# A change to a kernel

A Trainium2 kernel in Tile. Each change is traced through the code before it is run; then its result is given, and at the end why.

## The inputs

From the reference program:

~~~python
D_MODEL = 1024
BATCH = 1
SEQ = 256
DEPTH = 1
RET_HEADS = 4
RET_V_DIM = D_MODEL // 2 // RET_HEADS
RET_QK_DIM = RET_V_DIM // 2
RET_CHUNK = 128
ATT_HEAD_DIM = 64
ATT_HEADS = D_MODEL // 2 // ATT_HEAD_DIM
DILATED_CONFIGS = ((128, 1), (512, 4), (2048, 16))
N_EXPERTS = 16
EC_CAPACITY_FACTOR = 2
D_FF_EXPERT = 2048
RET_QK_W = RET_HEADS * RET_QK_DIM
RET_V_W = RET_HEADS * RET_V_DIM
ATT_W = ATT_HEADS * ATT_HEAD_DIM
MIX_WIDTH = RET_V_W + ATT_W
IN_PROJ_WIDTH = 2 * RET_QK_W + 2 * RET_V_W + 3 * ATT_W
RMS_EPS = 1e-6
GN_EPS = 1e-5
MASK_VALUE = -1e30
DEPTH_2 = 2
POOL_GROUPS = 4
POOL_GROUP_DIM = 128
POOL_WIDTH = POOL_GROUPS * POOL_GROUP_DIM
POOL_WINDOWS = (2, 4, 8, 16)
LRU_HEADS = 10
LRU_HEAD_DIM = 128
LRU_WIDTH = LRU_HEADS * LRU_HEAD_DIM
CONV_WIDTH = 4
LRU_C = 8.0
D_FF = 2816
EPS = 1e-6
IN_WIDTH = POOL_WIDTH + 2 * LRU_WIDTH + 2 * D_MODEL
_drawn_inputs = setup_inputs
def setup_inputs(seed=0):
    out = dict(first_inputs(seed))
    for name, value in second_inputs(seed + 1).items():
        if name != "x":
            out[name + "_2"] = value
    return out
def setup_inputs(seed=0):
    import zlib
    import numpy as np
    out = dict(_drawn_inputs(seed))
    spreads = {}
    factors = {'g_pre_mix': 3.035,
     'g_post_ffn': 8.0,
     'norm_ffn1_2': 5.054,
     'norm_mix_2': 3.944,
     'pool_b_2': 51.052,
     'conv_b_2': 3.479,
     'lru_b_a_2': 49.927,
     'lru_b_x_2': 38.147,
     'norm_ffn2_2': 5.966,
     'final_norm_2': 8.734}
    for name, (base, spread) in spreads.items():
        noise = np.random.default_rng([zlib.crc32(name.encode()), seed]).standard_normal(out[name].shape)
        drawn = base * np.exp(spread * noise) if base else spread * noise
        out[name] = __import__('jax').numpy.asarray(drawn.astype(out[name].dtype))
    for name, factor in factors.items():
        out[name] = (out[name] * factor).astype(out[name].dtype)
    return out
~~~

## The kernel

This version passes the check below. Parts that the changes do not touch are left out, as marked.

~~~python
import math
from contextlib import ExitStack
import concourse.bass as bass
import concourse.tile as tile
from concourse import mybir
from concourse.masks import make_identity
F32 = mybir.dt.float32
F32R = mybir.dt.float32r
I32 = mybir.dt.int32
AF = mybir.ActivationFunctionType
OP = mybir.AluOpType
AX = mybir.AxisListType
PSUM = bass.MemoryType.PSUM
P = 128
# ... lines 15 to 23 stand in the diff
    return slice(t * P, (t + 1) * P)
class K:
    def __init__(s, ctx, tc):
        s.ctx, s.tc, s.nc = ctx, tc, tc.nc
        s.cp = ctx.enter_context(tc.tile_pool(name="const", bufs=1))
        s.ring = ctx.enter_context(tc.tile_pool(name="ring", bufs=RA))
        s.ringb = None
        s.after = s.behind = s.front = s.pin = None
        s.nunit = s.npiece = 0
        s.ps = ctx.enter_context(tc.tile_pool(name="ps", bufs=2, space=PSUM))
        s.ident = s.cp.tile([P, P], F32, name="ident")
        make_identity(tc.nc, s.ident)
        s.mhalf = s.cp.tile([P, 1], F32, name="mhalf")
# ... lines 37 to 53 stand in the diff
        return t
    def split(s, src, eng=None):
        shape = list(src.shape)
        n = math.prod(shape[1:])
        t = s.wp.tile([P, 2, n], F32R, tag="w", name="hl")
        if len(shape) == 3:
            t = t.rearrange("p i (a b) -> p i a b", a=shape[1])
        a = s.nc.scalar.activation(t[:, 0], src, AF.Copy)
        b = (eng or s.nc.vector).tensor_tensor(t[:, 1], src, t[:, 0].bitcast(F32), OP.subtract)
        if s.after:
            for i, j in zip((a, b), s.after):
                s.queue(i, j)
        s.parts = (a, b)
        return t[:, 0], t[:, 1]
    def queue(s, ins, behind):
        s.tc.add_manual_dep(ins.ins, behind.ins.name, mybir.DependencyInfo(mybir.DependencyClass.NoSync, mybir.DependencyReason.DATA))
    def mm3(s, out, st, mv, start, stop):
# ... lines 71 to 102 stand in the diff
        nc.vector.tensor_scalar(q, y, v, y, OP.mult, OP.mult)
        nc.vector.tensor_scalar(q, q, -0.5, 1.5, OP.mult, OP.add)
        return y, q
    def log1p(s, p, e, z, z2, q):
        V = s.nc.vector
# ... lines 108 to 118 left out
    def load_rows(s, group, eng):
        rows = s.pd.tile([P, P], F32, tag="rows", name="rows", bufs=2)
        r = 0
        for _, v in group:
            yield rows, eng.dma_start(rows[r:r + v.shape[0], :], v)
            r += v.shape[0]
    def cols(s, group, rows, name):
        nc = s.nc
        res = {}
        n = sum(v.shape[0] for _, v in group)
        pt = s.bank("tr")
        nc.tensor.transpose(pt[:, :n], rows[:n, :], s.ident[:n, :n])
# ... lines 131 to 133 left out
        for k, v in group:
            res[k] = c[:, r:r + v.shape[0]]
            r += v.shape[0]
        return res
    def consts(s):
        nc = s.nc
        V = nc.vector
# ... lines 141 to 166 left out
    def mod_bank(s, I, i):
        pt = s.bank("up")
        for u in range(4):
            w = s.unit(I["w_ada"][0, u * 256:(u + 1) * 256, i * D:(i + 1) * D].rearrange("(a p) n -> p a n", p=P))
            for a in range(2):
                for n in range(2):
                    r = 32 * (2 * a + n)
                    s.nc.tensor.matmul(pt[r:r + 32, :], s.cb[:, 2 * u + a, :], w[:, a, half(n)], start=u == 0, stop=u == 3)
# ... lines 175 to 177 left out
    def mod_cols(s, I, i):
        V = s.nc.vector
        m = s.mod_bank(I, i)
        tp = s.bank("tr", (4, P))
        for j in range(4):
            s.nc.tensor.transpose(tp[:, j, :], m[:, tok(j)], s.ident)
        mc = s.sm.tile([P, 2, 4], F32, tag="mc", name="mc", bufs=4)
        v = tp.rearrange("p j (a n r) -> p a n j r", a=2, n=2)[:, :, :, :, 0]
# ... lines 186 to 188 left out
    def pieces(s, src):
        sh = list(src.shape)
        if len(sh) == 3:
            m = 512 // sh[2]
            vs = [src[:, i:i + m, :] for i in range(0, sh[1], m)]
        else:
            vs = [src[:, i:i + 512] for i in range(0, sh[1], 512)]
        res = []
        for v in vs:
            t = s.wp.tile([P, 2, 512], F32R, tag="w", name="hl")
            if len(sh) == 3:
                t = t.rearrange("p i (a b) -> p i a b", a=v.shape[1])
            s.nc.scalar.activation(t[:, 0], v, AF.Copy)
            s.npiece += 1
            eng = s.nc.gpsimd if s.npiece % PM == 0 else s.nc.vector
            eng.tensor_tensor(t[:, 1], v, t[:, 0].bitcast(F32), OP.subtract)
            res.append((t[:, 0], t[:, 1]))
        return res
    def mod_row(s, I, i, acc, eng):
        s.nc.gpsimd.memset(acc, 0.0)
        eng.dma_start(acc[0:1, :], I["b_ada"][0:1, i * D:(i + 1) * D])
    def mod_unit(s, I, i, u, acc, first):
        w = s.unit(I["w_ada"][0, u * 256:(u + 1) * 256, i * D:(i + 1) * D].rearrange("(a p) n -> p a n", p=P))
        for a in range(2):
            c = s.sc[:, 2 * u + a:2 * u + a + 1]
            if first and u + a == 0:
                s.nc.vector.tensor_scalar(acc, w[:, a, :], c, None, OP.mult)
            else:
                s.nc.vector.scalar_tensor_tensor(acc, w[:, a, :], c, acc, OP.mult, OP.add)
    def mod_sum_cols(s, i, acc):
        pt = s.bank("acc", (KT, 2))
        for k in range(KT):
            s.nc.tensor.matmul(pt[:, k, :], acc[:, tok(k)], s.one[:, :2], start=True, stop=True)
# ... lines 222 to 224 left out
    def mod_sum_rows(s, acc, out):
        for n in range(2):
            pt = s.bank("acc")
            s.nc.tensor.matmul(pt, s.one, acc[:, half(n)], start=True, stop=True)
            s.nc.vector.tensor_tensor(out[:, half(n)], pt, out[:, half(n)], OP.mult)
# ... lines 230 to 236 stand in the diff
        for n in range(2):
            nc.vector.tensor_scalar(xn[:, half(n)], x[:, t, half(n)], y, q, OP.mult, OP.mult)
        return xn
    def residual(s, t, x, src, g, y):
        nc = s.nc
        p = s.pa.tile([P, D], F32, tag="xn", name="p", bufs=2)
        for n in range(2):
            nc.vector.tensor_tensor(p[:, half(n)], src[n], g[:, half(n)], OP.mult)
# ... lines 245 to 254 stand in the diff
        return out
    def first(s, I, mid):
        nc, tc = s.nc, s.tc
        V, A, G, T = nc.vector, nc.scalar, nc.gpsimd, nc.tensor
        pa, pd, pe, sm = s.pa, s.pd, s.pe, s.sm
        x = s.cp.tile([P, 2, D], F32, name="x")
        rows = s.rows
        for t in range(2):
            nc.sync.dma_start(x[:, t, :], I["x"][0, tok(t), :])
        group = [(n, rows(I[n])) for n in ("c", "g_pre_mix", "g_pre_ffn", "b_ada")]
        c0 = s.cols(group, [r for r, _ in s.load_rows(group, A)][0], "cols0")
        s.bada = c0["b_ada"]
        lg = sm.tile([P, 8], F32, name="lg", bufs=1)
        for i, n in enumerate(("ret_decay_fwd", "ret_decay_bwd")):
# ... lines 269 to 277 left out
        xn = [s.norm_rows(t, x) for t in range(2)]
        xT = []
        for k in range(0, KT, 2):
            pt = s.bank("acc", (2, S))
            for j in range(2):
                for t in range(2):
                    T.transpose(pt[:, j, tok(t)], xn[t][:, tok(k + j)], s.ident)
            xT.append(pt)
# ... lines 286 to 291 left out
        for k in range(KT):
            src = xT[k // 2][:, k % 2, :]
            A.activation(h[0][:, k, :S], src, AF.Identity, scale=am[:, k:k + 1])
            V.scalar_tensor_tensor(h[1][:, k, :S], src, am[:, k:k + 1], h[0][:, k, :S].bitcast(F32), OP.mult, OP.subtract)
# ... lines 296 to 299 left out
        unit = lambda c: s.unit(wv[:, :, c * S:(c + 1) * S])
        def chan(u, j, n):
            pt = s.bank("up")[:, :n]
            for q, w in enumerate(s.pieces(u[:, :, tok(j)])):
                for k in range(4):
                    kk = 4 * q + k
                    s.mm3(pt, (w[0][:, k, :], w[1][:, k, :]), (h[0][:, kk, :n], h[1][:, kk, :n]), kk == 0, kk == KT - 1)
            return pt
        us = {c: unit(c) for c in (10, 11, 6, 8)}
        for q, c in enumerate((10, 11)):
            pt = s.bank("up", (2, S))
            ws = s.pieces(us[c])
            for t in range(2):
                for k in range(KT):
                    w = ws[k // 2]
                    s.mm3(pt[:, t, :], (h[0][:, k, tok(t)], h[1][:, k, tok(t)]), (w[0][:, k % 2, :], w[1][:, k % 2, :]), k == 0, k == KT - 1)
            A.activation(av[:, :, q * S:(q + 1) * S], pt, AF.Copy)
# ... lines 317 to 327 left out
        for hd in range(4):
# ... lines 329 to 336 left out
        def shift(c):
# ... lines 338 to 344 left out
            tp = s.bank("tr", (2, P))
# ... lines 346 to 382 left out
        def att_b(p):
            for i in range(2):
                w = att[p][i]
                tp = s.bank("tr", (2, S))
# ... lines 387 to 400 left out
        mv = sm.tile([P, 8, 2], F32, name="mv", bufs=1)
        prs = {}
        def ret_a(p):
# ... lines 404 to 408 left out
            for i in range(2):
                pr = prs[2 * p + i] = s.tmp()
                V.tensor_tensor(pr, dk[:, 2 * p + i, :], pts[i].rearrange("p s t -> p (s t)"), OP.mult)
        def ret_v(hd, v):
            tp = s.bank("tr", (2, P))
# ... lines 414 to 416 left out
        def ret_b(hd):
            py = s.bank("acc", (2, P))
            pr = prs[hd].rearrange("p (s t) -> p s t", s=2)
# ... lines 420 to 500 left out
        acc = s.accs()
        def mmo(k, ws, first, last, ts=(0, 1)):
# ... lines 503 to 513 left out
        pt = s.bank("up", (16,))
        wrs = sm.tile([P, 16], F32, name="wrs", bufs=1)
        V.tensor_reduce(wrs, wr.rearrange("p k e -> p e k"), AX.X, OP.add)
        T.matmul(pt, one, wrs, start=True, stop=True)
# ... lines 518 to 529 left out
        ws = [s.pieces(wu[1][:, k, :]) for k in range(2)]
# ... lines 531 to 566 left out
        xs = [pa.tile([P, D], F32, tag="xn", name="xs", bufs=2) for t in range(2)]
        for n in range(2):
            for t in range(2):
                o = half(n)
                s.queue(A.activation(xs[t][:, o], x[:, t, o], AF.Identity, scale=y2[t]), s.exp)
                A.activation(xh[:, t, o], xs[t][:, o], AF.Copy)
                G.tensor_tensor(xl[:, t, o], xs[t][:, o], xh[:, t, o].bitcast(F32), OP.subtract)
# ... lines 574 to 583 left out
        pt = s.bank("tr")
        for t in range(2):
            T.transpose(pt[:, t * ne:(t + 1) * ne], ce[:, t * P:(t + 1) * P], s.ident[:ne, :ne])
# ... lines 587 to 590 left out
        for e in (slice(0, 1), slice(1, ne)):
# ... lines 592 to 597 left out
        def gather(k, n, pt, dst):
            for t in range(2):
                sl = sall[:, t, :n].rearrange("p e c -> p (e c)")
                T.matmul(pt, xh[:, t, tok(k)], sl, start=t == 0, stop=False)
                T.matmul(pt, xl[:, t, tok(k)], sl, start=False, stop=t == 1)
            s.xev = V.tensor_scalar(dst, pt, af[:, k:k + 1], bf[:, k:k + 1], OP.mult, OP.add)
        def gather0(k):
            gather(k, 1, s.bank("tr")[:, :32], x0[:, k, :])
        def gathers(k):
            gather(k, ne, s.bank("acc"), xe[k // 2][:, k % 2, :])
        gf = t4("ya", (D,))
        def later():
            row = pa.tile([P, D], F32, tag="xn", name="row", bufs=2)
            s.queue(nc.sync.dma_start(row[0:1, :], I["b_ada"][0:1, 5 * D:]), s.udma)
            s.queue(nc.sync.dma_start(row[32:33, :], I["g_post_ffn"]), s.udma)
            yield [flat(n)[:, t, :].bitcast(F32) for t, n in enumerate(("hh", "hl"))]
            for n in range(2):
                pt = s.bank("tr")
                T.matmul(pt, one[32:33, :], row[32:33, half(n)], start=True, stop=True)
                V.tensor_copy(gf[:, half(n)], pt)
                pt = s.bank("tr")
                T.matmul(pt, one, accm[5][:, half(n)], start=True, stop=False)
                T.matmul(pt, one[0:1, :], row[0:1, half(n)], start=False, stop=True)
                V.tensor_tensor(gf[:, half(n)], pt, gf[:, half(n)], OP.mult)
            yield
        def extra(pool, tag, n, **kw):
            def load(v):
                m = 2048 // n
                us = []
                for q in range(n):
                    u = pool.tile([P, m], F32, tag=tag, name="wx", **kw)
                    s.udma = nc.sync.dma_start(u, v[:, q * m:(q + 1) * m])
                    us += [u[:, g * 512:(g + 1) * 512] for g in range(m // 512)]
                return us
            return load
        more = [extra(pe, "dk", 1), extra(pe, "yg", 1), extra(s.wp, "w", 2), extra(s.wp, "w", 2), extra(pa, "xn", 2, bufs=2)]
# ... lines 634 to 649 stand in the diff
        return x, end
    def experts(s, I, x0, xe, gts, gather0, gathers, later, mid, more):
        nc = s.nc
        V, A, T = nc.vector, nc.scalar, nc.tensor
        pa = s.pa
        NE = gts.shape[2]
        for e in range(NE):
            ec = slice(e * 32, e * 32 + 32)
            gu = [s.bank("acc") for _ in range(2)]
            for k in range(KT):
# ... lines 660 to 665 left out
                for i, w in enumerate(("w_gate_e", "w_up_e")):
                    n = 2 * k + i - RA - RB
                    v = I[w][0, e, tok(k), :]
                    if e == 0 and 0 <= n < len(more):
                        u = more[n](v)
                    else:
                        u = s.unit(v)
                        u = [u[:, g * 512:(g + 1) * 512] for g in range(4)]
                    for g in range(4):
                        T.matmul(gu[i][32 * g:32 * g + 32, :], xk, u[g], start=k == 0, stop=k == KT - 1)
# ... lines 676 to 679 left out
            if e == 1:
                steps = later()
                ye = next(steps)
            elif e == 2:
                next(steps)
            elif e:
# ... lines 686 to 690 left out
            pt = s.bank("tr", (4, P))
            for j in range(4):
                T.transpose(pt[:, j, :], h[:, tok(j)], s.ident)
            ht = s.tmp().rearrange("p (j c) -> p j c", j=4)
# ... lines 695 to 703 stand in the diff
                a = V.tensor_copy(gr, gts[:, t, e:e + 1, :].to_broadcast([P, 4, 32]))
                if e == 0:
                    s.queue(a, s.xev)
                T.transpose(pt[:, tok(t)], gr.rearrange("p a b -> p (a b)"), s.ident)
            gT = s.sm.tile([P, S], F32, tag="gT", name="gT", bufs=2)
# ... lines 709 to 730 stand in the diff
                    T.matmul(pt, gT[:, tok(t)], pr[:, half(n)], start=True, stop=True)
                    if e == 0:
# ... lines 733 to 745 stand in the diff
    def work(s, tag, shape=(S,), dt=F32):
        bufs = {"a": 10, "e": 10, "v": 4, "th": 2, "uc": 5, "gw": 4, "t": 1, "ug": 1}[tag]
        return s.mp.tile([P, *shape], dt, tag=tag, name=tag, bufs=bufs)
    def hilo(s, src):
        hi, lo = s.work("a", dt=F32R), s.work("e", dt=F32R)
        s.nc.scalar.activation(hi, src, AF.Copy)
        s.nc.vector.tensor_tensor(lo, src, hi.bitcast(F32), OP.subtract)
# ... lines 753 to 779 stand in the diff
        stage.load(h)
# ... lines 781 to 816 stand in the diff
        nc.gpsimd.iota(ri, pattern=[[1, 16]], base=1, channel_multiplier=0)
        s.rc = s.cp.tile([P, 16], F32, name="rc")
        nc.vector.tensor_copy(s.rc, ri)
        nc.vector.reciprocal(s.rc, s.rc)
    def lru_consts(s, lam):
        nc = s.nc
        n = lam.shape[1]
        a, e, z, z2, p, q = [s.sm.tile([P, n], F32, name=f"lc{i}", bufs=1) for i in range(6)]
        V = nc.vector
# ... lines 826 to 836 left out
class FFN:
    def __init__(self, s, x, g, wup, wdn, late=False):
        self.late = late
        self.s, self.x, self.g, self.wdn = s, x, g, wdn
        self.F = wdn.shape[0]
        self.NC = self.F // S
        self.wv = wup.rearrange("(k p) f -> p k f", p=P)
    def units(self, c):
# ... lines 845 to 851 stand in the diff
        self.g0 = [(s.work("a", dt=F32R), s.work("e", dt=F32R)) for j in range(2)]
    def split0(self, q, behind=(), eng=None):
        s = self.s
        self.w0[q // 2].append(s.split(self.us[q // 2][:, 4 * (q % 2):4 * (q % 2) + 4, :], eng))
        for i, j in zip(s.parts, behind):
# ... lines 857 to 869 stand in the diff
        for j in range(2):
            g = self.g0[j]
            nc.scalar.activation(g[0][:, tok(t)], pt[:, j, :], AF.Copy)
            nc.vector.tensor_tensor(g[1][:, tok(t)], pt[:, j, :], g[0][:, tok(t)].bitcast(F32), OP.subtract)
    def up(self, c):
        s, nc = self.s, self.s.nc
        us = self.units(c)
        res = []
        for j in range(2):
# ... lines 879 to 884 stand in the diff
            res.append(s.hilo(sg))
        return res
    def dunit(self, c):
        u = self.s.unit(self.wdn[c * S:(c + 1) * S, :].rearrange("(j p) n -> p j n", p=P))
        return [self.s.split(u[:, j, :]) for j in range(2)]
    def run(self):
        s = self.s
        NC = self.NC
        self.acc = s.accs()
        prev = self.g0
        for c in range(1, NC):
            s.after = self.after if c == 1 else None
            gs = self.up(c)
            if c < NC - 1:
                w = self.dunit(c - 1)
                for j in range(2):
# ... lines 901 to 916 stand in the diff
        self.wv = w_in.rearrange("(k p) f -> p k f", p=P)
    def in_unit(self, o):
        return self.s.unit(self.wv[:, :, o:o + S])
    def load(self, h):
        s, V = self.s, self.s.nc.vector
        self.h = h
        self.w0 = [self.gw(c) for c in range(2)]
        self.hb = s.sm.tile([P, 2, self.H], F32, tag="hb", name="hb", bufs=1)
        V.tensor_scalar(self.hb[:, 0, :], self.ba, 0.5, None, OP.mult)
        V.tensor_scalar(self.hb[:, 1, :], self.bx, 0.5, None, OP.mult)
        m = s.hp.tile([P, 2, D], F32, tag="m", name="m")
        self.m = [m[:, t, :] for t in range(2)]
    def gw(self, c):
        u = self.in_unit(self.NPO + 2 * self.NLR + c * S)
# ... lines 931 to 941 stand in the diff
        return pt
    def pool_tile(self, u, j, gi):
        s = self.s
        V, A, G = s.nc.vector, s.nc.scalar, s.nc.gpsimd
        W = 2 << gi
        pt = self.proj(u, j)
        up = s.work("uc", (16 + S,))
        G.memset(up[:, 0:16], 0.0)
        A.activation(up[:, 16:], pt, AF.Copy)
        cur = up
        for b in range(gi + 1):
            nx = s.work("uc", (16 + S,))
            sh = 1 << b
            lo = 2 * sh - 1
            G.tensor_tensor(nx[:, lo:], cur[:, lo:], cur[:, lo - sh:16 + S - sh], OP.add)
            cur = nx
        po = s.work("v")
        G.tensor_tensor(po[:, :W], cur[:, 16:16 + W], s.rc[:, :W], OP.mult)
        G.tensor_tensor(po[:, :W], po[:, :W], up[:, 16:16 + W], OP.subtract)
        V.scalar_tensor_tensor(po[:, W:], cur[:, 16 + W:], 1.0 / W, up[:, 16 + W:], OP.mult, OP.subtract)
        self.po[gi] = po
    def pool_out(self, gi):
        s = self.s
        V, po = s.nc.vector, self.po[gi]
        pg = s.bank("tr")[:, :S]
        s.nc.tensor.matmul(pg, self.pwt[:, gi, :], po, start=True, stop=True)
        V.tensor_scalar(po, pg, self.pool_b[:, gi:gi + 1], self.pool_sc[:, gi:gi + 1], OP.add, OP.mult)
        return s.hilo(po)
    def lru_tile(self, u, j, hd):
        s = self.s
        pt = self.proj(u, j)
        uc = self.uc[hd] = s.work("uc", (16 + S,))
        s.nc.gpsimd.memset(uc[:, 12:16], 0.0)
        s.nc.scalar.activation(uc[:, 16:], pt, AF.Copy)
    def conv(self, hd):
        s = self.s
        V, A = s.nc.vector, s.nc.scalar
        c = self.uc[hd]
        col = lambda ap: ap[:, hd:hd + 1]
        v = s.work("v")
# ... lines 982 to 985 left out
    def gates(self, hd):
        s = self.s
        V, A, v = s.nc.vector, s.nc.scalar, self.v[hd]
        col = lambda ap: ap[:, hd:hd + 1]
        pg = s.bank("tr", (2, S))
        th = s.work("th", (2, S))
        for i in range(2):
            s.nc.tensor.matmul(pg[:, i, :], self.gwt[hd][:, i, :], v, start=True, stop=True)
        for i in range(2):
            A.activation(th[:, i, :], pg[:, i, :], AF.Tanh, scale=0.5, bias=self.hb[:, i, hd:hd + 1])
        tt = self.tall[:, hd, :]
        A.activation(tt, th[:, 0, :], AF.Tanh, scale=col(self.l2), bias=col(self.l2))
        aa = s.work("a")
        A.activation(aa, th[:, 0, :], AF.Exp, scale=col(self.l4), bias=col(self.l4))
        V.scalar_tensor_tensor(aa, aa, 1.0, tt, OP.add, OP.mult)
        V.tensor_scalar(aa, aa, -1.0, 1.0, OP.mult, OP.add)
        e = s.work("e")
# ... lines 1003 to 1005 left out
    def side(self, x):
        self.credit += x
        while self.credit >= 0.5 and self.todo:
            f, hd = self.todo[0]
            if self.uc[hd] is None:
# ... lines 1011 to 1014 left out
    def glog(self, c):
        s = self.s
        w = self.gw(c)
        pt = s.bank("up", (2, S))
        for t in range(2):
            s.rowmm(pt[:, t, :], t, self.h, w)
        return pt
    def run(self):
        s, nc, H = self.s, self.s.nc, self.H
        V, A, G = nc.vector, nc.scalar, nc.gpsimd
        m = self.m
        self.uc, self.L = [None] * H, [None] * H
        self.v, self.po = [None] * H, [None] * 4
        self.todo, self.credit = [(self.conv, 0)], 0.0
        for hd in range(H):
            self.todo += ([(self.conv, hd + 1)] if hd + 1 < H else []) + [(self.gates, hd)]
        self.tall = s.work("t", (H, S))
        ug = s.work("ug", (H, S))
        self.gwt = []
        pw = []
        for c in range(2):
            s.after = self.after if c == 0 else None
            u = self.in_unit(c * S)
            if c == 0:
                self.pwt = s.work("th", (4, P))
                nc.sync.dma_start(self.pwt, self.pool_w.rearrange("g c d -> c g d"))
            for j in range(2):
                self.pool_tile(u, j, 2 * c + j)
                if c == 1:
                    pw.append(self.pool_out(j))
        s.after = None
# ... lines 1046 to 1058 stand in the diff
                A.activation(ug[:, 2 * c + j, :], self.proj(u, j), AF.Copy)
                self.side(RATE)
            if c == 0:
                acc = s.accs()
                for b in range(2):
                    u = s.unit(self.w_pup[b * S:(b + 1) * S, :].rearrange("(j p) n -> p j n", p=P))
                    for j in range(2):
                        gi = 2 * b + j
                        s.tokmm(acc, pw[gi], s.split(u[:, j, :]), gi == 0, gi == 3)
                for t in range(2):
                    V.scalar_tensor_tensor(m[t][:, half(0)], m[t][:, half(0)], 1.0, acc[t][0], OP.add, OP.mult)
        self.side(100)
        for c in (2, 3):
            pt = self.glog(c)
            for t in range(2):
# ... lines 1074 to 1080 stand in the diff
        for hd in range(H):
            tt, aa, e = self.L[hd]
            V.tensor_tensor(e, tt, e, OP.mult)
            V.tensor_tensor_scan(tt, aa, e, 0.0, OP.mult, OP.add)
            V.tensor_tensor(tt, ug[:, hd, :], tt, OP.mult)
            yl.append(s.hilo(tt))
# ... lines 1087 to 1095 stand in the diff
                A.activation(yall[:, t, 2 * n:2 * n + 2, :].rearrange("p c f -> p (c f)"), acc[t][n], AF.Copy)
        out = s.accs()
        def merge(c):
            pt = self.glog(4 + c)
# ... lines 1100 to 1128 stand in the diff
        return end, upd
def launch(tc, I, out):
    nc = tc.nc
    with ExitStack() as ctx:
        s = K(ctx, tc)
        def rows(ap):
            if len(ap.shape) == 3:
                ap = ap.rearrange("a b c -> a (b c)")
            if len(ap.shape) == 2:
# ... lines 1138 to 1140 left out
        with ExitStack() as c1:
            s.wp = c1.enter_context(tc.tile_pool(name="wpa", bufs=4))
            s.pe = c1.enter_context(tc.tile_pool(name="pe", bufs=1))
            s.pd = c1.enter_context(tc.tile_pool(name="pd", bufs=1))
            s.ringb = c1.enter_context(tc.tile_pool(name="ringb", bufs=RB))
            s.sm = c1.enter_context(tc.tile_pool(name="small1", bufs=4))
            s.pa = c1.enter_context(tc.tile_pool(name="pa", bufs=1))
            cols = {}
            def consts():
# ... lines 1150 to 1153 left out
                for g in groups:
                    for r, a in s.load_rows(g, nc.sync):
                        s.queue(a, s.udma)
                        yield
                    crow.append(r)
                yield
                for i, g in enumerate(groups):
# ... lines 1161 to 1165 left out
            x, end = s.first(I, mid)
            end(0)()
            add = end(1)
            s.ringb = None
# ... lines 1170 to 1174 left out
        for l in range(2):
            stages += [
                FFN(s, x, W("norm_ffn1", l), W("ffn1_w_up", l), W("ffn1_w_down", l), l == 0),
                Mixer(s, x, W("norm_mix", l), W("w_in", l), W("pool_w", l), C("pool_b", 4, l), C("pool_scale", 4, l),
                      W("w_pool_up", l), C("conv_w", 40, l).rearrange("p (k h) -> p k h", k=4), C("conv_b", 10, l),
                      W("lru_w_a", l), C("lru_b_a", 10, l), W("lru_w_x", l), C("lru_b_x", 10, l), l2[:, l * 10:(l + 1) * 10],
# ... lines 1181 to 1187 stand in the diff
        fn = s.work("ug", (D,))
        nc.sync.dma_start(fn, s.bcast(I["final_norm_2"], D))
        s.tail_out(x, end, upd, fn, out)
_INS = ["x", "c", "w_ada", "b_ada", "g_pre_mix", "g_post_mix", "g_pre_ffn", "g_post_ffn", "w_in", "ret_decay_fwd",
# ... lines 1192 to 1195 left out
def kernel(**inputs):
# ... lines 1197 to 1201 left out
    for name in _INS:
        a = np.ascontiguousarray(inputs[name])
        arrays[f"in_{name}_dram"] = a
        aps[name] = nc.dram_tensor(f"in_{name}_dram", a.shape, mybir.dt.from_np(a.dtype), kind="ExternalInput").ap()
    out = nc.dram_tensor("out_0_dram", (1, S, D), F32, kind="ExternalOutput").ap()
# ... lines 1207 to 1210 left out
~~~

## The check

Each version is built for the chip and then run in the instruction-level simulator with its race detector on. The run must end, and the outputs must be finite and agree with the reference within bounds. A version can fail by a data race, a semaphore race, a deadlock, NaN or inf, wrong values, a read of memory that it has not written, or a refusal by the build. The simulator fills memory that was never written with NaN and refuses most reads of bytes that still belong to an earlier tile. Tile gives a tile its slot at its first write; tiles of one tag take their slots in the order in which the code first writes them, while other ready work may be reordered; a deadlock over slots is found when the kernel is built.

## Change 1, to the kernel above

~~~diff
--- before.py
+++ after.py
@@ -15,9 +15,10 @@
 D = 1024
 KT = 8
 S = 256
-RA, RB = 6, 5
+RA, RB = 5, 6
 RATE = 0.5
 PM = 4
+EA, EB = 6, 7
 def half(n):
     return slice(n * 512, (n + 1) * 512)
 def tok(t):
@@ -37,17 +38,20 @@
         s.nc.vector.memset(s.mhalf, -0.5)
     def unit(s, view, t=None):
         r = s.ring
-        if s.ringb is not None and s.nunit % (RA + RB) % 2:
+        if s.ringb is not None and s.nunit % (RA + RB) % 2 == (RA > RB):
             r = s.ringb
         if t is None:
             s.nunit += 1
             t = r.tile([P, 2048], F32, tag="w", name="w")
-        if len(view.shape) == 3:
+        if len(view.shape) == 4:
+            t = t.rearrange("p (a b c) -> p a b c", a=view.shape[1], b=view.shape[2])
+        elif len(view.shape) == 3:
             a, b = view.shape[1:]
             t = t[:, : a * b].rearrange("p (a b) -> p a b", a=a)
         else:
             t = t[:, : view.shape[1]]
-        s.udma = s.nc.sync.dma_start(t, view)
+        for i in range(view.shape[1]) if len(view.shape) == 4 else (slice(None),):
+            s.udma = s.nc.sync.dma_start(t[:, i], view[:, i])
         if s.front:
             s.queue(s.udma, s.front)
             s.front = None
@@ -71,32 +75,42 @@
         mm = s.nc.tensor.matmul
         a = mm(out, st[0], mv[0], start=start, stop=False)
         mm(out, st[0], mv[1], start=False, stop=False)
-        mm(out, st[1], mv[0], start=False, stop=stop)
+        s.mm = mm(out, st[1], mv[0], start=False, stop=stop)
         if s.behind:
             s.queue(a, s.behind)
     def bank(s, tag, shape=(512,)):
         return s.ps.tile([P, *shape], F32, tag=tag, name=tag, bufs=4 if tag == "acc" else 2)
     def accs(s):
         return [[s.bank("acc") for n in range(2)] for t in range(2)]
-    def tokmm(s, acc, st, w, first, last, ts=(0, 1)):
-        for n in range(2):
+    def tokmm(s, acc, st, w, first, last, ts=(0, 1), ns=(0, 1)):
+        for n in ns:
             for t in ts:
                 s.mm3(acc[t][n], (st[0][:, tok(t)], st[1][:, tok(t)]), (w[0][:, half(n)], w[1][:, half(n)]), first, last)
+    def finish(s, acc, t, pairs, a, b):
+        ops = [(g[j], w[j]) for g, w in pairs for j in range(2)]
+        for i in range(a, b):
+            n, k = divmod((0, 1, 4, 2, 5, 3, 6, 7)[i], 4)
+            s.tokmm(acc, *ops[k], False, k == 3, (t,), (n,))
     def chanmm(s, out, w, h):
         for k in range(KT):
             s.mm3(out, (w[0][:, k, :], w[1][:, k, :]), (h[0][:, k, :], h[1][:, k, :]), k == 0, k == KT - 1)
     def rowmm(s, out, t, h, ws, k0=0, k1=KT):
+        mm = s.nc.tensor.matmul
         for k in range(k0, k1):
-            w = ws[k // 4]
-            s.mm3(out, (h[0][:, k, tok(t)], h[1][:, k, tok(t)]), (w[0][:, k % 4, :], w[1][:, k % 4, :]), k == 0, k == KT - 1)
+            for i in range(2):
+                a = mm(out, h[0][:, k, tok(t)], ws[k // 4][i][:, k % 4, :], start=k + i == 0, stop=False)
+                if s.behind:
+                    s.queue(a, s.behind)
+        for k in range(k0, k1):
+            s.mm = mm(out, h[1][:, k, tok(t)], ws[k // 4][0][:, k % 4, :], start=False, stop=k == KT - 1)
     def rstd(s, ss, n, eps, behind=None):
         nc = s.nc
         v = s.sm.tile([P, 1], F32, tag="v", name="v")
         a = nc.vector.tensor_scalar(v, ss[:, 0:1], 1.0 / n, eps, OP.mult, OP.add)
+        for i in range(1, ss.shape[1]):
+            a = nc.vector.scalar_tensor_tensor(v, ss[:, i:i + 1], 1.0 / n, v, OP.mult, OP.add)
         if behind:
             s.queue(a, behind)
-        for i in range(1, ss.shape[1]):
-            nc.vector.scalar_tensor_tensor(v, ss[:, i:i + 1], 1.0 / n, v, OP.mult, OP.add)
         y = s.sm.tile([P, 1], F32, tag="y", name="y")
         s.pow = nc.gpsimd.tensor_tensor(y, v, s.mhalf, OP.pow)
         q = s.sm.tile([P, 1], F32, tag="q", name="q")
@@ -230,7 +244,7 @@
     def norm_rows(s, t, x):
         nc = s.nc
         xn = s.pa.tile([P, D], F32, tag="xn", name="xn", bufs=2)
-        ss = s.sm.tile([P, 2], F32, tag="ss", name="ss")
+        ss = s.sm.tile([P, 3], F32, tag="ss", name="ss")[:, :2]
         for n in range(2):
             nc.scalar.activation(xn[:, half(n)], x[:, t, half(n)], AF.Square, accum_out=ss[:, n:n + 1])
         y, q = s.rstd(ss, D, 1e-6)
@@ -245,10 +259,10 @@
         for n in range(2):
             nc.vector.scalar_tensor_tensor(x[:, t, half(n)], p[:, half(n)], y, x[:, t, half(n)], OP.mult, OP.add)
     def rms(s, src, out=None, behind=None):
-        ss = s.sm.tile([P, 2], F32, tag="ss", name="ss")
+        ss = s.sm.tile([P, 3], F32, tag="ss", name="ss")[:, :len(src)]
         junk = s.tmp()
-        for n in range(2):
-            s.nc.scalar.activation(junk, src[n], AF.Square, accum_out=ss[:, n:n + 1])
+        for n, i in enumerate(src):
+            s.nc.scalar.activation(junk[:, :i.shape[1]], i, AF.Square, accum_out=ss[:, n:n + 1])
         y, q = s.rstd(ss, D, 1e-6, behind)
         out = y if out is None else out
         s.nc.vector.tensor_tensor(out, y, q, OP.mult)
@@ -634,16 +648,16 @@
         ye = s.experts(I, x0, xe, gts, gather0, gathers, later, mid, more)
         yx = s.cp.tile([P, 2], F32, name="yx")
         def end(t):
-            src = ye[t]
-            y = s.rms(src, yx[:, t:t + 1], s.pin)
-            for n in range(2):
-                a = V.tensor_tensor(src[n], src[n], gf[:, half(n)], OP.mult)
-                if s.pin:
+            src, bank = ye[t]
+            y = s.rms([i for i, _ in src], yx[:, t:t + 1], s.pin)
+            for n, (i, o) in enumerate(src):
+                a = V.tensor_tensor(i, i, gf[:, o], OP.mult)
+                if s.pin and n:
                     s.queue(a, s.pin)
             def add():
-                for n in range(2):
-                    o = x[:, t, half(n)]
-                    s.pin = V.scalar_tensor_tensor(o, src[n], y, o, OP.mult, OP.add)
+                for i in range(2):
+                    o = x[:, t, half(i)]
+                    s.pin = V.scalar_tensor_tensor(o, bank[i], y, o, OP.mult, OP.add)
                     if t:
                         s.queue(s.pin, s.xs)
             return add
@@ -695,9 +709,6 @@
             A.activation(ht, pt, AF.Copy)
             if e == NE - 1:
                 py = s.accs()
-                for t in range(2):
-                    for n in range(2):
-                        T.matmul(py[t][n], s.ident, ye[t][:, half(n)], start=True, stop=False)
             pt = s.bank("tr")
             for t in range(2):
                 gr = s.sm.tile([P, 4, 32], F32, tag="gr", name="gr", bufs=2)
@@ -709,22 +720,33 @@
             A.activation(gT, pt[:, :S], AF.Copy)
             dn = [s.bank("up") for _ in range(2)]
             wd = I["w_down_e"][0, e].rearrange("(g j p) n -> p j g n", g=4, p=P)
-            def down(n, j, u):
+            def down(n, j, u, c=slice(0, 512)):
                 for g in range(4):
-                    T.matmul(dn[n][32 * g:32 * g + 32, :], ht[:, j, 32 * g:32 * g + 32], u(g), start=j == 0, stop=j == 3)
+                    T.matmul(dn[n][32 * g:32 * g + 32, c], ht[:, j, 32 * g:32 * g + 32], u(g), start=j == 0, stop=j == 3)
             pr = pa.tile([P, D], F32, tag="xn", name="pr", bufs=2)
             if e < NE - 1:
                 for j in range(4):
                     us = [s.unit(wd[:, j, 2 * q:2 * q + 2, :]) for q in range(2)]
                     for n in range(2):
                         down(n, j, lambda g: us[g // 2][:, g % 2, half(n)])
+                A.activation(pr[:, half(0)], dn[0], AF.Copy)
+                V.tensor_copy(pr[:, half(1)], dn[1])
             else:
-                for n in range(2):
-                    for j in range(4):
-                        u = s.unit(wd[:, j, :, half(n)])
-                        down(n, j, lambda g: u[:, g, :])
-            A.activation(pr[:, half(0)], dn[0], AF.Copy)
-            V.tensor_copy(pr[:, half(1)], dn[1])
+                res = [([], py[t]) for t in range(2)]
+                for n, c in ((0, slice(0, 512)), (1, slice(0, 256)), (1, slice(256, 512))):
+                    w = c.stop - c.start
+                    o = slice(n * 512 + c.start, n * 512 + c.stop)
+                    m = 512 // w
+                    for t in range(2):
+                        T.matmul(py[t][n][:, c], s.ident, ye[t][:, o], start=True, stop=False)
+                    for j in range(0, 4, m):
+                        u = s.unit(wd[:, j:j + m, :, o])
+                        for i in range(m):
+                            down(n, j + i, lambda g: u[:, i, g, :], c)
+                    V.tensor_copy(pr[:, o], dn[n][:, c])
+                    for t in range(2):
+                        T.matmul(py[t][n][:, c], gT[:, tok(t)], pr[:, o], start=False, stop=True)
+                        res[t][0].append((py[t][n][:, c], o))
             def fin(t, e=e, gT=gT, pr=pr):
                 for n in range(2):
                     pt = s.bank("tr")
@@ -733,13 +755,10 @@
                         V.tensor_copy(ye[t][:, half(n)], pt)
                     else:
                         V.tensor_tensor(ye[t][:, half(n)], ye[t][:, half(n)], pt, OP.add)
-        for n in range(2):
-            for t in range(2):
-                T.matmul(py[t][n], gT[:, tok(t)], pr[:, half(n)], start=False, stop=True)
-        return py
+        return res
     def open2(s):
         ctx, tc = s.ctx, s.tc
-        s.wp = ctx.enter_context(tc.tile_pool(name="wp", bufs=8, reuse_waits="tile"))
+        s.wp = ctx.enter_context(tc.tile_pool(name="wp", bufs=9, reuse_waits="tile"))
         s.sm = ctx.enter_context(tc.tile_pool(name="small", bufs=3, reuse_waits="tile"))
         s.hp = ctx.enter_context(tc.tile_pool(name="hp", bufs=1, reuse_waits="tile"))
         s.mp = ctx.enter_context(tc.tile_pool(name="mp", bufs=1, reuse_waits="tile"))
@@ -753,27 +772,38 @@
         return hi, lo
     def new_h(s):
         return [s.hp.tile([P, KT, S], F32R, tag=n, name=n) for n in ("hTh", "hTl")]
-    def norm_t(s, t, x, upd, g, h):
+    def norm(s, t, x, upd, g, xn=None, both=False):
         nc = s.nc
-        xn = s.hp.tile([P, D], F32, tag="xn", name="xn", bufs=1)
+        if xn is None:
+            xn = s.hp.tile([P, D], F32, tag="xn", name="xn", bufs=1)
         ss = s.sm.tile([P, 2], F32, tag="ss", name="ss")
         for n in range(2):
+            o = half(n)
             upd(t, n)
-            s.sq = nc.scalar.activation(xn[:, half(n)], x[:, t, half(n)], AF.Square, accum_out=ss[:, n:n + 1])
-        y, q = s.rstd(ss, D, 1e-6)
+            s.sq = nc.scalar.activation(s.bank("tr") if both else xn[:, o], x[:, t, o], AF.Square, accum_out=ss[:, n:n + 1])
+            if both:
+                a = nc.vector.tensor_tensor(xn[:, o], x[:, t, o], g[:, o], OP.mult)
+        y, q = s.rstd(ss, D, 1e-6, a if both else None)
         nc.vector.tensor_tensor(y, y, q, OP.mult)
         for n in range(2):
-            s.xs = nc.vector.scalar_tensor_tensor(xn[:, half(n)], x[:, t, half(n)], y, g[:, half(n)], OP.mult, OP.mult)
-        for n in range(2):
-            pt = s.bank("tr", (4, P))
-            for j in range(4):
-                tr = nc.tensor.transpose(pt[:, j, :], xn[:, tok(n * 4 + j)], s.ident)
-            if n == 0:
-                tr0 = tr
-            hi, lo = [i[:, 4 * n:4 * n + 4, tok(t)] for i in h]
-            a = nc.scalar.activation(hi, pt, AF.Copy)
-            b = nc.vector.tensor_tensor(lo, pt, hi.bitcast(F32), OP.subtract)
-        return a, b, tr0
+            o = half(n)
+            if not both:
+                s.xs = nc.vector.scalar_tensor_tensor(xn[:, o], x[:, t, o], y, g[:, o], OP.mult, OP.mult)
+            elif n == 0:
+                s.xs = nc.vector.tensor_scalar(xn[:, o], xn[:, o], y, None, OP.mult)
+            else:
+                s.xa = nc.scalar.activation(xn[:, o], xn[:, o], AF.Copy, scale=y)
+        return xn
+    def cols_h(s, t, n, xn, h, behind=None):
+        nc = s.nc
+        pt = s.bank("tr", (4, P))
+        for j in range(4):
+            s.tr = nc.tensor.transpose(pt[:, j, :], xn[:, tok(n * 4 + j)], s.ident)
+            if behind:
+                s.queue(s.tr, behind)
+        hi, lo = [i[:, 4 * n:4 * n + 4, tok(t)] for i in h]
+        a = nc.scalar.activation(hi, pt, AF.Copy)
+        return a, nc.vector.tensor_tensor(lo, pt, hi.bitcast(F32), OP.subtract)
     def boundary(s, x, end, upd, stage):
         h = s.new_h()
         g = s.work("ug", (D,))
@@ -781,36 +811,46 @@
         s.front = s.nc.sync.dma_start(g, s.bcast(stage.g, D))
         s.queue(s.front, s.udma)
         end(0)
-        a, b, _ = s.norm_t(0, x, upd, g, h)
+        xn = s.norm(0, x, upd, g)
         if stage.late:
+            for n in range(2):
+                a, b = s.cols_h(0, n, xn, h)
             stage.split0(0, (s.sq, s.pow), s.nc.gpsimd)
             stage.split0(1, (s.sq, s.xs))
             stage.split0(2, (s.sq, s.pow), s.nc.gpsimd)
             s.xs = b
-        end(1)
-        if stage.late:
+            end(1)
             stage.split0(3, (a, s.pin))
+        else:
+            end(1, 0, EA)
+            s.cols_h(0, 0, xn, h, s.mm)
+            s.behind = s.tr
+            end(1, EA, EB)
+            s.cols_h(0, 1, xn, h, s.mm)
+            s.behind = s.tr
+            end(1, EB, 8)
+            s.behind = None
         pt = s.bank("up", (2, S))
         stage.head(0, pt, 0, 14)
-        *stage.after, tr = s.norm_t(1, x, upd, g, h)
-        s.behind = tr
-        stage.head(0, pt, 14, 16)
+        xn = s.norm(1, x, upd, g)
+        s.cols_h(1, 0, xn, h)
+        s.behind = s.tr
+        stage.head(0, pt, 14, 15)
+        stage.after = s.cols_h(1, 1, xn, h, s.mm)
+        s.behind = s.tr
+        stage.head(0, pt, 15, 16)
         s.behind = None
-        stage.head(1, s.bank("up", (2, S)), 0, 16)
+        pt = s.bank("up", (2, S))
+        stage.head(1, pt, 0, 8)
+        stage.turn(0)
+        stage.head(1, pt, 8, 16)
     def tail_out(s, x, end, upd, fn, out):
-        nc = s.nc
+        o = s.hp.tile([P, 2, D], F32, tag="m", name="o")
         for t in range(2):
             end(t)
-            xn = s.hp.tile([P, D], F32, tag="xn", name="xn", bufs=1)
-            ss = s.sm.tile([P, 2], F32, tag="ss", name="ss")
+            s.norm(t, x, upd, fn, o[:, t, :], True)
             for n in range(2):
-                upd(t, n)
-                nc.scalar.activation(xn[:, half(n)], x[:, t, half(n)], AF.Square, accum_out=ss[:, n:n + 1])
-            y, q = s.rstd(ss, D, 1e-6)
-            nc.vector.tensor_tensor(y, y, q, OP.mult)
-            for n in range(2):
-                nc.vector.scalar_tensor_tensor(xn[:, half(n)], x[:, t, half(n)], y, fn[:, half(n)], OP.mult, OP.mult)
-                (nc.sync if n else nc.scalar).dma_start(out[0, tok(t), half(n)], xn[:, half(n)])
+                (s.nc.sync, s.nc.scalar)[n].dma_start(out[0, tok(t), half(n)], o[:, t, half(n)])
     def pool_consts(s):
         nc = s.nc
         ri = s.cp.tile([P, 16], I32, name="ri")
@@ -845,7 +885,7 @@
         return [self.s.unit(self.wv[:, :, o + c * S:o + (c + 1) * S]) for o in (0, self.F)]
     def load(self, h):
         s = self.s
-        self.h = h
+        self.h, self.sg = h, {}
         self.us, self.w0 = self.units(0), [[], []]
         for q in range(0 if self.late else 4):
             self.split0(q)
@@ -857,13 +897,16 @@
             s.queue(i, j)
     def head(self, t, pt, k0, k1):
         s, nc = self.s, self.s.nc
-        for k in range(k0, k1):
-            s.rowmm(pt[:, k // KT, :], t, self.h, self.w0[k // KT], k % KT, k % KT + 1)
+        for k in range(k0, k1, 4):
+            s.rowmm(pt[:, k // KT, :], t, self.h, self.w0[k // KT], k % KT, min(k1 - k, 4) + k % KT)
         if k1 < 16:
             return
-        sg = s.work("v")
+        sg = self.sg[t] = s.work("v")
         nc.scalar.activation(sg, pt[:, 0, :], AF.Silu)
         nc.vector.tensor_tensor(sg, sg, pt[:, 1, :], OP.mult)
+    def turn(self, t):
+        s, nc = self.s, self.s.nc
+        sg = self.sg[t]
         pt = s.bank("tr", (2, P))
         for j in range(2):
             nc.tensor.transpose(pt[:, j, :], sg[:, tok(j)], s.ident)
@@ -879,6 +922,8 @@
             pt = s.bank("up", (2, S))
             for i in range(2):
                 s.chanmm(pt[:, i, :], s.split(us[i][:, :, tok(j)]), self.h)
+            if c == 1 and j == 0:
+                self.turn(1)
             sg = s.work("v")
             nc.scalar.activation(sg, pt[:, 0, :], AF.Silu)
             nc.vector.tensor_tensor(sg, sg, pt[:, 1, :], OP.mult)
@@ -901,16 +946,14 @@
                     s.tokmm(self.acc, prev[j], w[j], c == 1 and j == 0, False)
                 prev = gs
         last = [(prev, self.dunit(NC - 2)), (gs, self.dunit(NC - 1))]
-        def end(t):
-            for i, (g, w) in enumerate(last):
-                for j in range(2):
-                    s.tokmm(self.acc, g[j], w[j], False, i == 1 and j == 1, ts=(t,))
+        def end(t, a=0, b=8):
+            s.finish(self.acc, t, last, a, b)
         def upd(t, n):
             o = self.x[:, t, half(n)]
             s.nc.vector.scalar_tensor_tensor(o, self.acc[t][n], 0.5, o, OP.mult, OP.add)
         return end, upd
 class Mixer:
-    H, late = 10, None
+    H, late = 10, False
     NPO, NLR = 512, 1280
     def __init__(self, s, x, g, w_in, pool_w, pool_b, pool_sc, w_pup, cw, cb, wa, ba, wx, bx, l2, l4, w_lup, w_out):
         self.__dict__.update({k: v for k, v in locals().items() if k != "self"})
@@ -931,11 +974,13 @@
         return [self.s.split(u[:, 4 * i:4 * i + 4, :]) for i in range(2)]
     def head(self, t, pt, k0, k1):
         s = self.s
-        for k in range(k0, k1):
-            s.rowmm(pt[:, k // KT, :], t, self.h, self.w0[k // KT], k % KT, k % KT + 1)
+        for k in range(k0, k1, 4):
+            s.rowmm(pt[:, k // KT, :], t, self.h, self.w0[k // KT], k % KT, min(k1 - k, 4) + k % KT)
         if k1 < 16:
             return
         s.nc.scalar.activation(self.m[t][:, :2 * S].rearrange("p (c f) -> p c f", c=2), pt, AF.Tanh, scale=0.5)
+    def turn(self, t):
+        pass
     def proj(self, u, j):
         pt = self.s.bank("up")[:, :S]
         self.s.chanmm(pt, self.s.split(u[:, :, tok(j)]), self.h)
@@ -1046,13 +1091,13 @@
         for c in range(5):
             u = self.in_unit(self.NPO + c * S)
             for j in range(2):
-                if c == 0:
-                    pw.append(self.pool_out(2 + j))
                 g = s.work("gw", (2, P))
                 for i, w in enumerate((self.wa, self.wx)):
                     nc.sync.dma_start(g[:, i], w[2 * c + j])
                 self.gwt.append(g)
                 self.lru_tile(u, j, 2 * c + j)
+                if c == 0:
+                    pw.append(self.pool_out(2 + j))
                 self.side(RATE)
             u = self.in_unit(self.NPO + self.NLR + c * S)
             for j in range(2):
@@ -1074,7 +1119,8 @@
                 o = m[t][:, c * S:(c + 1) * S]
                 A.activation(o, pt[:, t, :], AF.Tanh, scale=0.5)
                 V.scalar_tensor_tensor(o, o, 1.0, acc[t][1][:, (c - 2) * S:(c - 1) * S], OP.add, OP.mult)
-        A.activation(self.tall, self.tall, AF.Sqrt, scale=0.25)
+        for h in (slice(0, 2), slice(2, H)):
+            A.activation(self.tall[:, h], self.tall[:, h], AF.Sqrt, scale=0.25)
         for i in range(2):
             A.activation(ug[:, 5 * i:5 * i + 5], ug[:, 5 * i:5 * i + 5], AF.Gelu_apprx_tanh)
         yl = []
@@ -1087,9 +1133,11 @@
         acc = s.accs()
         for c in range(5):
             u = s.unit(self.w_lup[c * S:(c + 1) * S, :].rearrange("(j p) n -> p j n", p=P))
-            for j in range(2):
-                hd = 2 * c + j
-                s.tokmm(acc, yl[hd], s.split(u[:, j, :]), hd == 0, hd == H - 1)
+            ws = [s.split(u[:, j, :]) for j in range(2)]
+            for n in range(2):
+                for j in range(2):
+                    hd = 2 * c + j
+                    s.tokmm(acc, yl[hd], ws[j], hd == 0, hd == H - 1, ns=(n,))
         yall = s.work("t", (2, 4, S))
         for n in range(2):
             for t in range(2):
@@ -1100,29 +1148,31 @@
             sg = s.work("th", (2, S))
             A.activation(sg, pt, AF.Tanh, scale=0.5)
             o = slice(c * S, (c + 1) * S)
-            tp = s.bank("tr", (2, S))
             for t in range(2):
                 V.scalar_tensor_tensor(sg[:, t, :], sg[:, t, :], 1.0, yall[:, t, c, :], OP.add, OP.mult)
                 V.tensor_tensor(m[t][:, o], sg[:, t, :], m[t][:, o], OP.add)
+        def turn(c):
+            tp = s.bank("tr", (2, S))
+            for t in range(2):
                 for j in range(2):
                     nc.tensor.transpose(tp[:, j, tok(t)], m[t][:, tok(2 * c + j)], s.ident)
             return [s.hilo(tp[:, j, :]) for j in range(2)]
         def wout(c):
             u = s.unit(self.w_out[c * S:(c + 1) * S, :].rearrange("(j p) n -> p j n", p=P))
             return [s.split(u[:, j, :]) for j in range(2)]
-        prev = merge(0)
-        for c in range(1, 3):
-            mt = merge(c)
-            w = wout(c - 1)
+        merge(0)
+        merge(1)
+        mt = [turn(0)]
+        for c in range(2, 4):
+            merge(c)
+            mt.append(turn(c - 1))
+            w = wout(c - 2)
             for j in range(2):
-                s.tokmm(out, prev[j], w[j], c == 1 and j == 0, False)
-            prev = mt
-        mt = merge(3)
-        last = [(prev, wout(2)), (mt, wout(3))]
-        def end(t):
-            for i, (g, w) in enumerate(last):
-                for j in range(2):
-                    s.tokmm(out, g[j], w[j], False, i == 1 and j == 1, ts=(t,))
+                s.tokmm(out, mt[c - 2][j], w[j], c == 2 and j == 0, False)
+        mt.append(turn(3))
+        last = [(mt[c], wout(c)) for c in (2, 3)]
+        def end(t, a=0, b=8):
+            s.finish(out, t, last, a, b)
         def upd(t, n):
             o = self.x[:, t, half(n)]
             V.scalar_tensor_tensor(o, out[t][n], 0.5, o, OP.mult, OP.add)
@@ -1181,7 +1231,7 @@
                       l4[:, l * 10:(l + 1) * 10], W("w_lru_up", l), W("w_out", l)),
                 FFN(s, x, W("norm_ffn2", l), W("ffn2_w_up", l), W("ffn2_w_down", l)),
             ]
-        end, upd = (lambda t: t and add()), (lambda t, n: None)
+        end, upd = (lambda t, a=0, b=8: t and add()), (lambda t, n: None)
         for st in stages:
             s.boundary(x, end, upd, st)
             end, upd = st.run()
~~~

### Trace

1. The hunks, in order.
- Constants: `RA, RB = 5, 6`, plus new `EA, EB = 6, 7`.
- `unit`: ring choice, a 4-D view, and one DMA per outer index.
- `mm3`, `tokmm`, `finish`, `rowmm`, `rstd`: `s.mm`, an `ns` argument, a new matmul order, and a moved NoSync edge.
- `norm_rows`, `rms`: `ss` becomes three columns wide, and `src` has a variable length.
- `end`/`add` in `first`, and the last expert: `py` banks filled in column pieces 512, 256, 256.
- `open2`: `wp` goes to 9 buffers.
- `norm`, `cols_h`, `boundary`, `tail_out`: the normalisation is split up. Tag "m" holds the output and "tr" banks hold junk.
- `FFN.head`/`turn`, `up`, `end`.
- `Mixer`: `head`, `pool_out` position, Sqrt in slices, `lup` order, `merge`/`turn`.

2. Ring choice. The test is `s.nunit % 11 % 2 == (RA > RB)`, and `RA > RB` is False. Residues 0, 2, 4, 6, 8, 10 go to `ringb` (6 slots) and 1, 3, 5, 7, 9 go to `ring` (5 slots). While `ringb` is set, unit i+11 goes to the same ring as unit i, and the two rings hold 11 slots in all, as before with 6 and 5. The last expert issues 4 + 2 + 2 = 8 units, against 2·4 = 8 before, and `n = 2 * k + i - RA - RB` keeps its sum of 11.

3. Space. A ring tile is 2048·4 = 8192 bytes and a `wp` tile is 2·1024·4 = 8192 bytes. The second phase loses one and gains one. In the first phase 5 + 6 replaces 6 + 5. Net growth is nil, apart from 4 bytes in `ss`.

4. 4-D units. `wd[:, j:j + m, :, o]` is [128, 1, 4, 512] or [128, 2, 4, 256], both 2048 elements. The loop issues `t[:, i]` from `view[:, i]`, so all `m` parts are written before `u[:, i, g, :]` is read. For 2-D and 3-D views `slice(None)` leaves the old single DMA. The lambda is called inside `down` at once, so `i` is not stale.

5. Does the second start in a shared bank destroy a partial sum? For n=1, `dn[1][:, 0:256]` runs j=0..3 to `stop`, is copied, and then columns 256:512 start. The Trainium skill's PSUM page says a first matmul clears the bits, not the data, of the whole bank in the quadrants it writes. The 0:256 group takes no further addition, so its data stays. `py[t][1]` behaves the same way: identity start and `gT` stop on 0:256, then the pair on 256:512. The copy from `dn[1]` and the next write of that bank are on two engines in one bank, which Tile serialises.

6. `pr[:, o]` is written just before it is read, for each of the three pieces, and they cover 0:512, 512:768, 768:1024. `ye[t][:, o]` was completed by the earlier `fin` calls; the identity matmuls only move later, and no printed line writes `ye` between. First writes of `py` now go (0,0), (1,0), (0,1), (1,1) over four "acc" slots. The `gu` banks are done by then, as `ht` derives from them.

7. `res[t]` is a pair (list of three, `py[t]`), and `src, bank = ye[t]` unpacks it. `rms` gets widths 512, 256, 256, and `ss[:, :3]` is filled by n=0, 1, 2. `rstd` seeds with column 0 and adds columns 1 and 2. The in-place products cover all columns once, and `add` reads `bank[0]`, `bank[1]` whole. Each VectorE operation has one PSUM tensor input. Other callers of `rms` lie in omitted lines and cannot be checked.

8. `rowmm` and `head`. `head(0, pt, 0, 14)` takes k=0 (0..4), 4 (4..8), 8 (0..4 of the second half), 12 (4..6). Then 14 gives 6..7 and 15 gives 7..8. `start` is true only at k=0, i=0, and `stop` only at k=7 in the second loop. Each k gets hi·hi, hi·lo, lo·hi. The second half's start follows the first half's stop.

9. `finish`. The table gives (n,k): (0,0), (0,1), (1,0), (0,2), (1,1), (0,3), (1,2), (1,3). All eight appear once, and k=3 is last in each n. The cuts 0–6, 6–7, 7–8 cover the range, and `upd(1, n)` follows the last cut. The default `end` lambda accepts `a` and `b`.

10. Could the ordering edges form a circle? `cols_h(0, 0, xn, h, s.mm)` puts transposes behind an earlier matmul, and `s.behind = s.tr` puts later matmuls behind those transposes. Each edge points backwards in the code. `xn` depends on `end(0)` only, which precedes `end(1, ...)`. In the late stage `s.mm` comes from `head(0, pt, 14, 15)` before `cols_h(1, 1, ...)` uses it. `split` pairs a ScalarE and a VectorE instruction with the same two engines in `stage.after`.

11. Is `h` complete where read? Token half 0 is written by two `cols_h(0, n)` calls before `head(0, ...)` in both branches, and half 1 before `head(1, ...)`. The single `xn` slot is next written in `norm(1)`, after the last transposes of `norm(0)`'s tile.

12. `turn`. `sg[0]` and `sg[1]` hold two of four "v" slots. `turn(0)` makes the first write of both `g0` pairs, columns 0:128. `turn(1)`, inside `up(1)` at j=0, writes 128:256 before `work("v")` is taken there and before `prev[j]` is used by `tokmm`. So `g0` is whole at its first read.

13. `wp` at the boundary: `last` keeps 4 tiles and `w0` keeps 4, so 8 of 9. The "a"/"e" slots in `Mixer`: `mt` holds at most 8 of 10, after `yl` was consumed by the `lup` matmuls.

14. `Mixer` merge order: `merge(0)`, `merge(1)`, `turn(0)`; c=2: `merge(2)`, `turn(1)`, `wout(0)` with start; c=3: `merge(3)`, `turn(2)`, `wout(1)`; then `turn(3)` and `last` = 2, 3. Every turn follows its merge. In `lup` each n starts at hd 0 and stops at hd 9. `pool_out(2 + j)` moves behind `lru_tile` yet stays before `side`; `pwt` keeps one of two "th" slots, leaving one for `gates`. The Sqrt slices 0:2 and 2:10 cover `tall`.

15. `tail_out`. `o` uses tag "m", [P, 2, D], the shape of the mixer's `m`, which is dead by the last FFN. Square writes fp32 into a "tr" bank, legal for ScalarE. `xn[:, o]` is first written by `tensor_tensor` with `g`, then scaled by `y`: half 0 on VectorE, half 1 by `AF.Copy, scale=y`. The ScalarE page allows a [128,1] pointer scale in ACTIVATE, with nothing barring it for Copy. Product x·g·y is unchanged up to rounding.

16. Weighing. No fault was met. The riskiest new access is the second `start=True` in `dn[1]` and `py[t][1]`, closed by the `stop` on columns 0:256 beforehand. Residual doubt lies in the Copy with a pointer scale, the omitted callers of `rms`, and slot timing in omitted lines. The forecast is that the version will pass.

Verdict before the run: it passes the check (chance of passing: 83 in 100).

### Result

The version passed the check.

## Why change 1 passed

A near version read memory that it had not written, or went out of bounds:

~~~text
RuntimeError: Attempt to read data for sbuf tensor ss_113 (id: 17) accessed memory that's uninitialized
~~~

From that version to this one:

~~~diff
--- before.py
+++ after.py
@@ -245,5 +245,5 @@
         nc = s.nc
         xn = s.pa.tile([P, D], F32, tag="xn", name="xn", bufs=2)
-        ss = s.sm.tile([P, 3], F32, tag="ss", name="ss")
+        ss = s.sm.tile([P, 3], F32, tag="ss", name="ss")[:, :2]
         for n in range(2):
             nc.scalar.activation(xn[:, half(n)], x[:, t, half(n)], AF.Square, accum_out=ss[:, n:n + 1])
@@ -710,7 +710,4 @@
             if e == NE - 1:
                 py = s.accs()
-                for t in range(2):
-                    for n in range(2):
-                        T.matmul(py[t][n], s.ident, ye[t][:, half(n)], start=True, stop=False)
             pt = s.bank("tr")
             for t in range(2):
@@ -741,4 +738,6 @@
                     o = slice(n * 512 + c.start, n * 512 + c.stop)
                     m = 512 // w
+                    for t in range(2):
+                        T.matmul(py[t][n][:, c], s.ident, ye[t][:, o], start=True, stop=False)
                     for j in range(0, 4, m):
                         u = s.unit(wd[:, j:j + m, :, o])
~~~

`rstd` sums every column it is given: `for i in range(1, ss.shape[1])`. The change widens `ss` to three columns because `rms` now receives pieces of 512, 256 and 256 columns for the last expert. `norm_rows` still squares two halves, `for n in range(2)`, so it writes columns 0 and 1 only.

The passing version ends the allocation with `[:, :2]`, so `ss.shape[1]` is 2 and the loop stops after column 1. In `rms`, `[:, :len(src)]` gives a view of three columns for the last expert's pieces, and `enumerate(src)` fills all three.

The near version lacked that slice in `norm_rows`. `rstd` then read `ss[:, 2:3]`, which nothing had written, and the message names `ss_113` as uninitialized. The rule comes from the code and the message.

The near version also differed in where the identity matmuls stood: over the whole banks of `py`, before the pieces. That hunk does not touch `ss`, and the message says nothing about it. In the passing version each piece's identity start is followed by its own `gT` stop. By the Trainium skill's PSUM page a start clears bits and not data, so columns 0:256 keep their finished sum when 256:512 starts.

On a chip. No chip run of this version is shown, and a pass in the simulator leaves that open.

The trace in hindsight. The forecast was right, but no step tested the place where the near version broke. Step 1 lists `norm_rows` as "three columns wide" and omits the `[:, :2]` view. Step 7 counts the writes against the reads for `rms` only: three written, three read; the pair for `norm_rows` is two written, two read.

Step 3's "apart from 4 bytes in `ss`" is false for the pool: 8 to 12 declared bytes in each of four slots is 16 bytes, and nothing once each slot is padded to 32 bytes.

Step 5 rightly closes the second start in a bank. The run settles step 16's doubts for the checker: `AF.Copy` with `scale=y`, the slots in omitted lines, and the callers of `rms` there.

To carry over. When a scratch tile is widened for one caller and a shared helper loops over `shape[1]`, check for every caller that the view passed has exactly as many columns as that caller writes.
